# A change to a kernel

A Trainium2 kernel in raw Bass. Each change is traced through the code before it is run; then its result is given, and at the end why.

## The inputs

From the reference program:

~~~python
D_MODEL = 1024
BATCH = 1
SEQ = 512
DEPTH = 1
D_CONV = D_MODEL
CONV_K = 3
HEAD_DIM = 64
N_HEADS = D_MODEL // HEAD_DIM
N_KV_HEADS = 4
GROUP = N_HEADS // N_KV_HEADS
D_ATTN = N_HEADS * HEAD_DIM
D_KV = N_KV_HEADS * HEAD_DIM
WINDOW = 128
BLOCK = 128
ROPE_THETA = 10000.0
D_FF = 2816
N_MOD = 9
EPS = 1e-6
ADA_INIT = 0.5
NEG_INF = -1e30
IN_SPLITS = [D_CONV, D_CONV, D_CONV, D_ATTN, D_KV, D_KV, D_MODEL, D_MODEL]
IN_OFFSETS = [int(o) for o in np.cumsum(IN_SPLITS)[:-1]]
D_IN = int(sum(IN_SPLITS))
MIX_WIDTH = D_MODEL
NSA_WIDTH = MIX_WIDTH // 2
NSA_HEAD_DIM = 64
NSA_HEADS = NSA_WIDTH // NSA_HEAD_DIM
NSA_KV_HEADS = 2
NSA_GROUP = NSA_HEADS // NSA_KV_HEADS
NSA_KV_WIDTH = NSA_KV_HEADS * NSA_HEAD_DIM
CMP_STRIDE = 16
CMP_BLOCK = 2 * CMP_STRIDE
CMP_HIDDEN = 4 * NSA_HEAD_DIM
SEL_BLOCK = 64
N_SELECT = 16
WINDOW_2 = 512
Q_BLOCK = 128
FORCED_SCORE = 1.0e4
MLSTM_WIDTH = MIX_WIDTH - NSA_WIDTH
MLSTM_HEADS = 4
MLSTM_V_DIM = MLSTM_WIDTH // MLSTM_HEADS
def setup_inputs(seed=0):
    out = dict(first_inputs(seed))
    for name, value in second_inputs(seed + 1).items():
        if name != "x":
            out[name + "_2"] = value
    return out
def setup_inputs(seed=0):
    import zlib
    import numpy as np
    out = dict(_drawn_inputs(seed))
    spreads = {}
    factors = {'g_ffn1': 4.738,
     'sinks': 8.0,
     'g_ffn2': 4.909,
     'cmp_pos_k_2': 52.788,
     'cmp_pos_v_2': 7.582,
     'conv_b_2': 6.631,
     'mlstm_norm_2': 3.897,
     'mix_norm_post_2': 3.607,
     'xattn_norm_pre_2': 4.443,
     'mem_norm_2': 2.742,
     'xattn_norm_post_2': 13.285,
     'ffn_norm_pre_2': 11.202,
     'ffn_norm_post_2': 22.535}
    for name, (base, spread) in spreads.items():
        noise = np.random.default_rng([zlib.crc32(name.encode()), seed]).standard_normal(out[name].shape)
        drawn = base * np.exp(spread * noise) if base else spread * noise
        out[name] = __import__('jax').numpy.asarray(drawn.astype(out[name].dtype))
    for name, factor in factors.items():
        out[name] = (out[name] * factor).astype(out[name].dtype)
    return out
~~~

## The kernel

This version passes the check below. Parts that the changes do not touch are left out, as marked.

~~~python
from contextlib import ExitStack
import numpy as np
import concourse.bass as bass
from concourse import mybir
F32 = mybir.dt.float32
F32R = mybir.dt.float32r
ALU = mybir.AluOpType
ACT = mybir.ActivationFunctionType
AX = mybir.AxisListType.X
P = 128
S = 512
D = 1024
DT = D // P
NT = S // P
FF = 2816
FT = FF // P
MEM = 256
HD = 64
NEG = -1e30
EPS = 1e-6
THIRDS = (8, 8, 6)
BLOCK = P * DT * 2 * P
SECTIONS = (("ffn1", 34), ("conv", 12), ("zconv", 8), ("q", 4), ("k", 1), ("v", 1), ("za", 4),
            ("attnproj", 4), ("out1", 4), ("ffn2", 34), ("kvc", 1), ("misc", 1), ("vv", 1), ("kk", 1), ("nqa", 1),
            ("mq", 1), ("cmpk", 2), ("mk", 1), ("cmpv", 2), ("nqb", 1), ("mo", 2), ("mv", 2), ("out2", 4),
            ("memk", 4),
            ("memv", 4), ("xq", 4), ("xo", 4), ("ffn3", 34))
AT, NB = {}, 0
for _name, _n in SECTIONS:
    AT[_name] = NB
    NB += _n
STORED = (1, 0, 2, 3, 4, 6, 12, 13, 7, 14, 15, 5, 10, 11, 8, 9)
CMP = (AT["cmpk"], AT["cmpk"] + 1, AT["cmpv"], AT["cmpv"] + 1)
ADA_BLOCKS = 9 * DT // 2
# ... lines 35 to 40 stand in the diff
    return b + START + 1
def used(b):
    return b + START + 1 - (4 if not isinstance(b, int) else sum(c <= b for c in CMP))
COLS = (("c", 8), ("b_ada", 72), ("g_ffn1", 8), ("g_mix", 8), ("g_ffn2", 8), ("g_final", 8),
        ("conv", 24), ("mixpre", 8), ("mixpost", 8), ("xpre", 8), ("memn", 8), ("xpost", 8),
        ("fpre", 8), ("fpost", 8), ("conv2", 16), ("conv2b", 4), ("mlnorm", 4), ("pos_k", 16),
        ("pos_v", 16), ("sinks", 16), ("gate_bias", 2))
CAT, NCOL = {}, 0
for _name, _n in COLS:
    CAT[_name] = NCOL
    NCOL += _n
CONSTS = (("ident", 128), ("rot", 128), ("swap", 128), ("tri", 512), ("cos", 512), ("sin", 512),
          ("mask", 256), ("maskT", 128), ("valid", 1))
KAT, NCONST = {}, 0
for _name, _n in CONSTS:
    KAT[_name] = NCONST
    NCONST += _n
NDIST = S + P
class Joined:
    def __init__(self, first, second):
        self.first, self.second = first, second
    def __getitem__(self, at):
        rows, t, cut = at
        return (self.first if t < NT else self.second)[rows, t, cut]
class Steps:
    def __init__(self, sem, names):
        self.sem, self.names, self.given = sem, names, 0
# ... lines 68 to 74 left out
def build(nc, ten):
    ctx = ExitStack()
    with ctx:
        def sem(name):
            return ctx.enter_context(nc.semaphore(name))
# ... lines 80 to 107 left out
        raw = [sb(f"raw{k}", [P, DT, 256]) for k in range(2)]
# ... lines 109 to 111 left out
        w_lo = [sb(f"w_lo{k}", [P, DT, 256], F32R) for k in range(2)]
# ... lines 113 to 247 left out
            vx = alloc(s, "vx", [P, 2, D])
            mt = alloc(s, "mt", [P, DT, MEM])
            mem32 = [alloc(s, f"mem32_{k}", [P, MEM]) for k in range(2)]
            with ExitStack() as t:
                sc3 = [*(alloc(t, f"sc3_{k}", [P, 2, 256]) for k in range(2)), normed2[0]]
                pt3 = [alloc(t, "pt3", [P, 2, 256]), normed2[1]]
        ada_slots += ada_raw
        assert len(ada_slots) == ADA_FIRST
        scratch = nc.dram_tensor("bias_rows", (8, P, NDIST), F32, kind="Internal").ap()
        def col(name, i=0, n=1):
            return cols[:, CAT[name] + i:CAT[name] + i + n]
        def const(name, n=None):
            width = dict(CONSTS)[name] if n is None else n
            return consts[:, KAT[name]:KAT[name] + width]
        ident = const("ident")
        s_raw = spare[:]
        t_high_of, t_low_of = {1: t_hi, 2: t_hi3}, {1: t_lo, 2: t_lo3}
        s_high_of, s_low_of = {1: s_hi, 2: s_hi3}, {1: s_lo, 2: s_lo3}
        t_raw_of, t1_raw_of = {1: t_raw, 2: t_raw3}, {1: t1_raw, 2: t1_raw3}
        full_of = {1: act_full, 2: act_full3}
        kept = nc.dram_tensor("kept_x", (P, 6 * S), F32, kind="Internal").ap()
        x_in, cols_in, consts_in, w2_in = sem("x_in"), sem("cols_in"), sem("consts_in"), sem("w2_in")
        ident_in = sem("ident_in")
        ada_first_in = [sem(f"ada_first_in{b}") for b in range(ADA_FIRST)]
# ... lines 272 to 277 stand in the diff
        ada_step, ada_sum = sem("ada_step"), sem("ada_sum")
        ada_zero = sem("ada_zero")
        half_low = sem("half_low")
        quarter_ready, ada_turned, ada_folded = sem("quarter_ready"), sem("ada_turned"), sem("ada_folded")
        filled, v_step = sem("filled"), sem("v_step")
        c_ready, mods_ready = sem("c_ready"), sem("mods_ready")
        sq_ready, sumsq_step = sem("sq_ready"), sem("sumsq_step")
        ms_ready, root_ready = sem("ms_ready"), sem("root_ready")
        rinv_ready, rstd_ready = sem("rinv_ready"), sem("rstd_ready")
        normed_ready, act32_ready, act_ready = sem("normed_ready"), sem("act32_ready"), sem("act_ready")
        gsq_ready, gsum_step, twosum_ready = sem("gsq_ready"), sem("gsum_step"), sem("twosum_ready")
        final_ready = sem("final_ready")
        xsum_ready, xprod_ready = sem("xsum_ready"), sem("xprod_ready")
        froot_ready, frinv_ready, fnorm_ready = sem("froot_ready"), sem("frinv_ready"), sem("fnorm_ready")
        scaled_ready = sem("scaled_ready")
        x_ready, mem_hi, mem_ready = sem("x_ready"), sem("mem_hi"), sem("mem_ready")
        silu_ready, hid_ready = sem("silu_ready"), sem("hid_ready")
        early_used, early_hi, early_lo = sem("early_used"), sem("early_hi"), sem("early_lo")
        first_hi, second_quarter = sem("first_hi"), sem("second_quarter")
        relb_ready, brow_sum, brow_copied = sem("relb_ready"), sem("brow_sum"), sem("brow_copied")
        brow_out = sem("brow_out")
        table_in = sem("table_in")
        cgate_ready, sig_ready, merged_ready = sem("cgate_ready"), sem("sig_ready"), sem("merged_ready")
        merged_hi = sem("merged_hi")
# ... lines 302 to 327 left out
        ma = Steps(sem("mlstm_act"), ["exp", "ln", "aT", "em", "nmax0", "nmax1"] + [
# ... lines 329 to 331 left out
            + ["square2", "square3", "root"] + [f"hi{h}" for h in heads4])
# ... lines 333 to 444 left out
        def _(sp):
            def load(p, k, stored=None):
                at = 2 * p + k if stored is None else stored
                src = ten["weights"][bass.ds(at * BLOCK, BLOCK)]
                sp.dma_start(raw[k][:].rearrange("p t n -> p (t n)"),
                             src.rearrange("(p n) -> p n", p=P)).then_inc(raw_in[k], 16)
            def next_load(p, k, stored=None):
                sp.wait_ge(split_lo, 2 * p + k - 1)
                load(p, k, stored)
            def load_ada(b, k):
                src = ten["ada"][bass.ds(b * BLOCK, BLOCK)]
                sp.dma_start(ada_raw[k][:].rearrange("p t n -> p (t n)"),
                             src.rearrange("(p n) -> p n", p=P)).then_inc(ada_in[k], 16)
# ... lines 458 to 460 left out
            def load_first(b):
                sp.dma_start(ada_slots[b][:].rearrange("p u n -> p (u n)"),
                             ten["ada"][b * BLOCK:(b + 1) * BLOCK].rearrange("(p n) -> p n", p=P)) \
                    .then_inc(ada_first_in[b], 16)
            for u in range(2):
                sp.dma_start(rel[64 * u:64 * u + 32, :], ten["rel"]).then_inc(rel_in, 16)
            sp.dma_start(selector[64:97, :], ten["selector"]).then_inc(sel_in, 16)
            sp.dma_start(x[:], ten["x"]).then_inc(x_in, 16)
            load_first(0)
            load_first(1)
            sp.dma_start(ident, ten["consts"][:, 0:P]).then_inc(ident_in, 16)
# ... lines 472 to 483 left out
            sp.dma_start(consts[:, P:], ten["consts"][:, P:]).then_inc(consts_in, 16)
            for e, name in enumerate(("w2k", "w2v")):
                sp.dma_start(w2[:, e], ten[name].rearrange("(i p) n -> p i n", p=P)).then_inc(w2_in, 16)
# ... lines 487 to 508 left out
            for i, (h, m, n) in enumerate(TAIL_OUT):
                sp.wait_ge(x_ready, 3 * DT + i + 1)
                sp.dma_start(ten["out"][:, m:m + n, token_half(h)],
# ... lines 512 to 514 left out
        def _(pe):
# ... lines 516 to 524 left out
            def first_block_fm(p, k, rounded, ready, offset=0):
                b = 2 * p + k
                pe.wait_ge(split_lo, b + 1)
                pe.wait_ge(block_used, b + 1 - offset)
                for t in range(DT):
                    cuts = [slice(u * P, u * P + P) for u in range(2)]
                    pe.wait_ge(act32_ready, rounded + t + 1)
                    for u in range(2):
                        out = ps[:, 2 * k + u, :]
                        mm(out, w_hi[k][:, t, cuts[u]], act_hi[:, t, :], t == 0, False)
                        mm(out, w_lo[k][:, t, cuts[u]], act_hi[:, t, :], False, False)
# ... lines 536 to 540 left out
            def block_fm(p, k, sources, ready=None, tiles=DT, n=S, offset=0, between=None,
                         first_half=None):
                b = 2 * p + k
                if first_half is None:
                    pe.wait_ge(split_lo, b + 1)
# ... lines 546 to 548 left out
                for t in range(tiles):
                    if first_half is not None and t == 4:
                        pe.wait_ge(split_lo, b + 1)
# ... lines 552 to 555 left out
                    for u in range(2):
                        hi, lo = sources[u]
                        cut = slice(u * P, u * P + P)
                        out = ps[:, 2 * k + u, 0:n]
                        mm(out, w_hi[k][:, t, cut], hi[:, t, 0:n], t == 0, False)
                        mm(out, w_hi[k][:, t, cut], lo[:, t, 0:n], False, False)
                        last = mm(out, w_lo[k][:, t, cut], hi[:, t, 0:n], False, t == tiles - 1)
                last.then_inc(block_done, 1)
            def block_by_halves(b, offset):
                k = b % 2
                for t in range(DT):
# ... lines 567 to 569 left out
                    if t == 4:
                        pe.wait_ge(split_lo, b + 1)
                    for u in range(2):
# ... lines 573 to 576 left out
                        last = mm(out, w_lo[k][:, t, cut], act_hi[:, t, :], False, t == DT - 1)
                last.then_inc(block_done, 1)
            def seven_products(p, k, idx, offset):
# ... lines 580 to 584 left out
                w, s2, ahi, alo = (w_hi[k], w_lo[k]), (s_hi[k], s_lo[k]), act_hi, act_lo
# ... lines 586 to 601 left out
                pe.wait_ge(split_lo, b + 1)
# ... lines 603 to 612 left out
            def last_block(b, hi, lo, tiles=DT, offset=0, begin=None):
                k = b % 2
                pe.wait_ge(split_lo, b + 1)
                pe.wait_ge(block_used, used(b) - START)
                for u in range(2):
                    cut = slice(u * P, u * P + P)
                    out = ps[:, 2 * k + u, :]
                    for t in range(tiles):
# ... lines 621 to 625 left out
                        mm(out, w_hi[k][:, t, cut], hi[:, t, :], t == 0, False)
                        mm(out, w_hi[k][:, t, cut], lo[:, t, :], False, False)
                        last = mm(out, w_lo[k][:, t, cut], hi[:, t, :], False, t == tiles - 1)
                    last.then_inc(block_done if u else half_done, 1)
                halves[0] += 1
            def block_tm(p, k, hi, lo, tokens=NT, offset=0, between=None):
                b = 2 * p + k
                pe.wait_ge(split_lo, b + 1)
                pe.wait_ge(block_used, b + 1 - offset)
                for i in range(tokens):
# ... lines 636 to 639 left out
                    for t in range(DT):
                        mm(out, hi[:, t, cut], w_hi[k][:, t, :], t == 0, False)
                        mm(out, lo[:, t, cut], w_hi[k][:, t, :], False, False)
                        last = mm(out, hi[:, t, cut], w_lo[k][:, t, :], False, t == DT - 1)
# ... lines 644 to 650 left out
            def add_columns(src, blocks=NT, stop=False):
                for i in range(blocks):
                    last = mm(ps[:, 4, i:i + 1], src[:, i * P:i * P + P], ones[:, 0:1], False,
# ... lines 654 to 749 left out
            def two_blocks(b0, base, offset, rounded=40):
                for t in range(DT + 1):
                    for k, tile in ((0, t), (1, t - 1)):
                        if not 0 <= tile < DT:
                            continue
                        if tile == 0:
                            pe.wait_ge(split_lo, b0 + k + 1)
                            pe.wait_ge(block_used, b0 + k + 1 - offset)
                        pe.wait_ge(act32_ready, rounded + tile + 1)
                        for u in range(2):
# ... lines 760 to 762 left out
                            mm(out, w_lo[k][:, tile, cut], act_hi[:, tile, :], False, False)
# ... lines 764 to 786 left out
            def token_tail(b, tiles):
                def products(k, u, h, first=0, end=tiles):
                    cut = slice(u * P, u * P + P)
                    out, tokens = tail_bank(k, u, h), token_half(h)
                    for t in range(first, end):
                        mm(out, w_hi[k][:, t, cut], hid_hi[:, t, tokens], t == 0, False)
                        mm(out, w_hi[k][:, t, cut], hid_lo[:, t, tokens], False, False)
                        last = mm(out, w_lo[k][:, t, cut], hid_hi[:, t, tokens], False, t == tiles - 1)
                    return last
                def sums(h, src, stop=False):
                    for i in range(2):
                        at = 2 * h + i
                        last = mm(ps[:, 4, at:at + 1], src[:, i * P:i * P + P], ones[:, 0:1], False, stop and i == 1)
# ... lines 800 to 812 left out
                for k in range(2):
                    pe.wait_ge(split_lo, b + k + 1)
# ... lines 815 to 836 left out
            def ffn(idx, b0, act_base, offset=0, begin=None, paired=False, tail=False):
                src = [(act_hi, act_lo)] * 2
# ... lines 839 to 841 left out
                for third, n in enumerate(THIRDS):
                    s = (b0 + 12 * third) // 2
                    for first, end in gu_loops(n, ada):
                        if paired and third == 0:
                            two_blocks(b0, act_base, offset)
                            block_by_halves(b0 + 2, offset)
                            block_fm(s + 1, 1, src, offset=offset)
# ... lines 849 to 852 left out
                        if not paired and third == 0 and first == 0:
                            first_block_fm(s, 0, 8 * (2 * idx), act_base, offset)
                            block_fm(s, 1, src, offset=offset, first_half=2 if idx == 1 else None)
                            first = 1
                        if plain > first:
                            with pe.Fori(first, plain) as i:
                                for k in range(2):
                                    block_fm(s + i, k, src, offset=offset)
# ... lines 861 to 883 left out
            def attention(g0, g1, fill=None, behind=None, ahead=None):
                def part(r):
# ... lines 886 to 888 left out
                    if c == 0 and u == 0:
                        pe.wait_ge(split_lo, b + 1)
# ... lines 891 to 894 left out
                    if AT["mv"] <= b < AT["mv"] + 2:
# ... lines 896 to 898 left out
                        for t in range(4 * (c % 2), 4 * (c % 2) + 4):
                            mm(out, act_hi[:, t, cut], w_hi[k][:, t, :], t == 0, False)
                            mm(out, act_lo[:, t, cut], w_hi[k][:, t, :], False, False)
                            last = mm(out, act_hi[:, t, cut], w_lo[k][:, t, :], False, t == DT - 1)
                    else:
                        cut = slice(u * P, u * P + P)
                        out = ps[:, 7, :]
                        for t in (2 * c, 2 * c + 1):
                            mm(out, w_hi[k][:, t, cut], act_hi[:, t, :], t == 0, False)
                            mm(out, w_hi[k][:, t, cut], act_lo[:, t, :], False, False)
                            last = mm(out, w_lo[k][:, t, cut], act_hi[:, t, :], False, t == DT - 1)
# ... lines 910 to 1091 left out
            ffn(0, AT["ffn1"], 0)
# ... lines 1093 to 1130 left out
            pe.wait_ge(split_lo, AT["misc"] + 1)
            pe.wait_ge(block_used, used(AT["misc"]) - START)
            for t in range(DT):
                mm(ps[:, 2, :], w_hi[1][:, t, 0:P], act_hi[:, t, :], t == 0, False)
                mm(ps[:, 2, :], w_hi[1][:, t, 0:P], act_lo[:, t, :], False, False)
                last = mm(ps[:, 2, :], w_lo[1][:, t, 0:P], act_hi[:, t, :], False, t == DT - 1)
# ... lines 1137 to 1157 left out
            def compress(e):
                wait(cd, f"lo{e}")
                for half in range(2):
                    b = CMP[2 * e + half]
                    pe.wait_ge(split_lo, b + 1)
                    for t in range(DT):
# ... lines 1164 to 1167 left out
                        last = mm(out, cb_hi[e][:, j, :], w_lo[k][:, t, :], False, j == 15)
# ... lines 1169 to 1173 left out
            def query_piece(first, end):
                b = AT["nqb"]
                if first == 0:
                    pe.wait_ge(split_lo, b + 1)
                    pe.wait_ge(block_used, used(AT["mq"]))
                for t in range(first, end):
                    for u in range(2):
# ... lines 1181 to 1184 left out
                        last = mm(out, w_lo[1][:, t, cut], act_hi[:, t, :], False, t == DT - 1)
# ... lines 1186 to 1270 left out
            def piece(b, first, end):
                k = b % 2
                if first == 0:
                    pe.wait_ge(split_lo, b + 1)
                    pe.wait_ge(block_used, used(b) - START)
                for t in range(first, end):
                    if t >= 4:
                        pe.wait_ge(act_ready, 36 + t + 1)
                    for u in range(2):
# ... lines 1280 to 1283 left out
                        last = mm(out, w_lo[k][:, t, cut], mixed_hi[:, t, :], False, t == DT - 1)
# ... lines 1285 to 1326 left out
            def cross_out(u, first, end):
                b = AT["xo"]
                if first == 0 and u == 0:
                    pe.wait_ge(split_lo, b + 1)
                    pe.wait_ge(block_used, used(b - 2))
                cut = slice(u * P, u * P + P)
                for t in range(first, end):
                    pe.wait_ge(out_lo, outs_before[L2] + t + 1)
                    mm(ps[:, u, :], w_hi[0][:, t, cut], act_hi[:, t, :], t == 0, False)
                    mm(ps[:, u, :], w_hi[0][:, t, cut], act_lo[:, t, :], False, False)
                    last = mm(ps[:, u, :], w_lo[0][:, t, cut], act_hi[:, t, :], False, t == DT - 1)
                return last
            attention(L2, L3, behind=cross_out)
            for u in range(2):
                last = cross_out(u, 4, DT)
            last.then_inc(block_done, 1)
            for q in (1, 2):
                block_fm(AT["xo"] // 2 + q // 2, q % 2, act, offset=4)
            last_block(AT["xo"] + 3, act_hi, act_lo, begin=begin_three_stats)
            three_stats()
            ffn(2, AT["ffn3"], 52, offset=4, paired=True, tail=True)
        @block.scalar
        def _(act):
            norms = [0]
            count = {"normed": 0, "half": 0}
            def fn(out, in_, func=ACT.Copy, **kw):
# ... lines 1353 to 1359 stand in the diff
                    for half in range(2):
# ... lines 1361 to 1366 stand in the diff
                    hi((b + 1) // 2, (b + 1) % 2)
            def squares(t, src, n=S):
                nn = norms[0]
                if t == 0:
                    if nn:
                        act.wait_ge(ms_ready, nn)
                    fn(sumsq[:, 0:n], src, ACT.Square).then_inc(sq_ready, 1)
                    norms[0] += 1
                    return
                nn -= 1
                if t == DT - 2:
                    fn(warm[:], eps[:, 0:1], ACT.Sqrt)
                if t >= 3 or nn:
                    act.wait_ge(sumsq_step, 5 * nn + max(0, t - 2))
                fn(square[t % 2][:, 0:n], src, ACT.Square).then_inc(sq_ready, 1)
            def take_root(blocks=NT):
                act.wait_ge(ms_ready, norms[0])
                fn(root[:, 0:blocks], ps[:, 4, 0:blocks], ACT.Sqrt, bias=eps[:, 0:1],
                   scale=1.0 / D).then_inc(root_ready, 1)
            def prenorm(shift=None, first=0, end=DT, after=None, full=None):
                for t in range(first, end):
                    if after is not None and t:
                        after(t - 1)
                    act.wait_ge(normed_ready, count["normed"] + 1)
# ... lines 1391 to 1409 left out
            def ffn_seven(idx, b0, source):
                t_hi, t_raw, t1_raw = t_high_of[idx], t_raw_of[idx], t1_raw_of[idx]
                s_hi = s_high_of[idx]
                def high_half(b, half):
# ... lines 1414 to 1420 left out
                    fn(w_hi[k][:, tiles, :], raw[k][:, tiles, :]).then_inc(split_hi if half else early_hi, 1)
                def high(b):
# ... lines 1423 to 1427 left out
                    fn(w_hi[k][:], raw[k][:]).then_inc(split_hi, 1)
# ... lines 1429 to 1446 left out
                if idx == 2:
                    high_half(b0 + 2, 0)
                    fn(warm[:], eps[:, 0:1], ACT.Silu)
                for third, n in enumerate(THIRDS):
                    b = b0 + 12 * third
# ... lines 1452 to 1481 left out
            def gained_squares(t, source, name="g_final", use=0):
                scale = col(name, t)
                if t == 0:
                    fn(gsum[:], source, ACT.Square, scale=scale).then_inc(gsq_ready, 1)
                elif t < DT - 2:
                    if t >= 3:
                        act.wait_ge(gsum_step, 5 * use + t - 2)
                    fn(gsquare[t % 2][:], source, ACT.Square, scale=scale).then_inc(gsq_ready, 1)
            def token_tail(b0, tiles):
                def gain_y(m, h=None):
                    cut = slice(0, S) if h is None else token_half(h)
                    fn(tail_gain[:, m, cut], y[:, m, cut],
                       scale=col("fpost", m)).then_inc(tail_gained, 1)
# ... lines 1495 to 1498 left out
                def half_root(h):
                    act.wait_ge(ms_ready, norms[0] + h)
                    fn(root[:, 2 * h:2 * h + 2], ps[:, 4, 2 * h:2 * h + 2], ACT.Sqrt, bias=eps[:, 0:1],
                       scale=1.0 / D).then_inc(root_ready, 1)
                act.wait_ge(block_used, used(b0))
# ... lines 1504 to 1507 left out
                hi_next(b0 + 1)
                act.wait_ge(raw_in[1], 16 * ((b0 + 3) // 2 + 1))
                act.wait_ge(block_done, b0 + 4)
                fn(w_hi[1][:, 0:tiles, :], raw[1][:, 0:tiles, :]).then_inc(split_hi, 1)
                fn(warm[:], eps[:, 0:1], ACT.Sqrt)
                act.wait_ge(block_used, used(b0 + 1))
                for t in (2, 3):
                    squares(t, y[:, t, :])
                act.wait_ge(tail_used, 1)
                square_half(0, 4, 0)
                for t in (2, 3):
                    gain_y(t)
                for t in (4, 5):
                    gain_y(t, 0)
                act.wait_ge(tail_used, 2)
                square_half(1, 6, 0)
                for t in (6, 7):
                    gain_y(t, 0)
                half_root(0)
                act.wait_ge(tail_used, 3)
                square_half(2, 4, 1)
                for t in (4, 5):
                    gain_y(t, 1)
                for u in range(2):
                    act.wait_ge(tail_used, 4 + u)
                    square_half(3, 6 + u, 1, u, 1)
                    gain_y(6 + u, 1)
                half_root(1)
            def ffn(b0, source, gained=False, second_split=False, tail=False):
                for third, n in enumerate(THIRDS):
# ... lines 1538 to 1544 stand in the diff
                    for k in range(2 * peeled):
                        step(0, k)
                    with act.Fori(peeled, n // 2) as i:
                        for k in range(2):
                            step(i, k)
                    s += n // 2
# ... lines 1551 to 1557 stand in the diff
                        residual_squares(2 * s, source, gained=gained)
            def residual_squares(b0, source, gained=False, prepared=False):
                for q in range(4):
                    b = b0 + q
                    if q or not prepared:
                        hi_next(b)
                    if q == 3:
                        count["half"] += 1
                        act.wait_ge(half_used, count["half"])
                        squares(6, source[:, 6, :])
                    act.wait_ge(block_used, used(b))
                    for t in (2 * q, 2 * q + 1):
                        if t != 6:
                            squares(t, source[:, t, :])
                        if gained is True:
                            gained_squares(t, source[:, t, :])
                        elif gained:
                            gained_squares(t, source[:, t, :], gained, 1)
            def attention(g0, g1, fill=None, ahead=None):
                def exps(g, heads=(0, 1)):
                    act.wait_ge(biased, g + 1)
                    nk = nkeys(g)
                    if items[g][0] == "local":
                        act.wait_ge(sink_set, g + 1)
                        nk += 1
                    for a in heads:
                        last = fn(sc(g)[:, a, 0:nk], sc(g)[:, a, 0:nk], ACT.Exp, scale=-1.0,
# ... lines 1585 to 1603 left out
                def hi_quarter(r):
                    m, quarter = divmod(r, 8)
                    if quarter < 4:
# ... lines 1607 to 1611 left out
                        last = fn(w_hi[k][:, cut, :], raw[k][:, cut, :])
                        if quarter == 3:
                            last.then_inc(split_hi, 1)
# ... lines 1615 to 1630 left out
                if items[g0][0] == "sparse":
# ... lines 1632 to 1635 left out
                    for a in range(g0, g1, 3):
# ... lines 1637 to 1665 left out
                        if items[a] == ("sparse", 2, 3, 0):
                            act.wait_ge(block_used, used(AT["mo"] + 1))
                            fn(mo[:], mo[:], ACT.Tanh, scale=0.5).then_inc(ca.sem, ca.one("mo"))
# ... lines 1669 to 1676 left out
            act.dma_start(cols[:], ten["cols"]).then_inc(cols_in, 16)
            act.dma_start(selector[0:33, :], ten["selector"]).then_inc(sel_in, 16)
            act.wait_ge(cols_in, 16)
            fn(c_act[:], col("c", 0, DT), ACT.Silu).then_inc(c_ready, 1)
            def bias_rows(pair):
                act.wait_ge(brow_sum, pair + 1)
                for u in range(2):
                    k = 4 * (pair % 2) + 2 * u
                    fn(biasrow[2 * pair + u][:], ps[:, k:k + 2, :].rearrange("p a n -> p (a n)")[:, 0:NDIST],
                       scale=-1.0).then_inc(brow_copied, 1)
# ... lines 1687 to 1700 left out
            for u in range(2):
                half = slice(4 * u, 4 * u + 4)
                fn(w_hi[0][:, half, :], raw[0][:, half, :]).then_inc(split_hi if u else first_hi, 1)
            def second_hi(t):
                if t == 0:
                    act.wait_ge(raw_in[1], 16)
                if t < 4:
                    pair = slice(2 * t, 2 * t + 2)
                    fn(w_hi[1][:, pair, :], raw[1][:, pair, :]).then_inc(split_hi if t == 3 else second_quarter, 1)
            act.wait_ge(mods_ready, 1)
            prenorm(mods[:, 0:8], after=second_hi)
            ffn(AT["ffn1"], x, second_split=True)
# ... lines 1713 to 1724 left out
            with act.Fori(0, 4) as i:
                for k in range(2):
                    hi(AT["zconv"] // 2 + i + k, 1 - k)
# ... lines 1728 to 1734 left out
            for r in range(5):
# ... lines 1736 to 1742 left out
                fn(unrot[b % 2][:], ps[:, 2 * (b % 2):2 * (b % 2) + 2, :],
                   scale=-HD ** -0.5 if r < 4 else 1.0).then_inc(unrot_ready, 1)
# ... lines 1745 to 1767 left out
            fn(root[:], twosum[:], ACT.Sqrt, scale=1.0 / D).then_inc(root_ready, 1)
# ... lines 1769 to 1793 left out
            fn(nq_hi[:, 0:2, :], ps[:, 0:2, :], scale=-HD ** -0.5).then_inc(qk_hi, 1)
# ... lines 1795 to 1826 left out
            fn(nq_hi[:, 2:4, :], ps[:, 2:4, :], scale=-HD ** -0.5).then_inc(qk_hi, 1)
            def negated(h, bank):
                wait(mp, f"max{h}")
                fn(nmax[h][:], ps[:, bank, :], scale=-1.0).then_inc(ma.sem, ma.one(f"nmax{h}"))
# ... lines 1831 to 1876 left out
            for h in heads4:
                wait(md, f"m{h}")
                fn(act_hi[:, 4 + h, :], num[:, h, :]).then_inc(ma.sem, ma.one(f"hi{h}"))
            act.wait_ge(act_ready, 44)
            act.dma_start(mt[:], ten["mem"]).then_inc(mem_in, 16)
# ... lines 1882 to 1917 left out
            for q in range(4):
# ... lines 1919 to 1922 left out
                fn(qx_hi[:, pair, :], ps[:, 2 * (q % 2):2 * (q % 2) + 2, :],
                   scale=-MEM ** -0.5).then_inc(qk_hi, 1)
            attention(L2, L3)
            residual_squares(AT["xo"], y, gained="xpost")
            hi((AT["ffn3"] + 1) // 2, 1)
            take_root()
            act.wait_ge(twosum_ready, 2)
            fn(root[:, NT:], twosum[:, NT:], ACT.Sqrt, bias=eps[:, 0:1], scale=1.0 / D).then_inc(froot_ready, 1)
            prenorm(full=act_full3)
            act.wait_ge(x_ready, 3 * DT)
            act.dma_start(kept, x[:, 0:6, :].rearrange("p t n -> p (t n)")).then_inc(x_kept, 16)
            ffn_seven(2, AT["ffn3"], y)
        @block.gpsimd
        def _(pool):
            for t in range(1, DT - 2):
                pool.wait_ge(sq_ready, t + 1)
                if t > 1:
                    pool.wait_ge(sumsq_step, t - 1)
                nc.gpsimd.tensor_tensor(sumsq[:], sumsq[:], square[t % 2][:], ALU.add).then_inc(sumsq_step, 1)
            for t in range(4):
                pool.wait_ge(split_hi if t == 3 else second_quarter, 2 if t == 3 else t + 1)
                pair = slice(2 * t, 2 * t + 2)
                if t == 3:
                    pool.wait_ge(split_lo, 1)
                ins = nc.gpsimd.tensor_tensor(w_lo[1][:, pair, :], raw[1][:, pair, :],
# ... lines 1948 to 1953 stand in the diff
                pool.wait_ge(scores_ready, g + 1)
                if g >= 3:
                    pool.wait_ge(turned, g - 2)
                nc.gpsimd.tensor_copy(sc(g)[:, :, nk:nk + 1],
                                      negsink[:, 2 * j:2 * j + 2].unsqueeze(2)).then_inc(sink_set, 1)
            def sum_square(t):
                pool.wait_ge(sq_ready, DT * XPRE_NORM + t + 1)
                if t > 1:
                    pool.wait_ge(sumsq_step, 5 * XPRE_NORM + t - 1)
                nc.gpsimd.tensor_tensor(sumsq[:], sumsq[:], square[t % 2][:], ALU.add).then_inc(sumsq_step, 1)
            def residual(t):
                pool.wait_ge(scaled_ready, t + 1)
                nc.gpsimd.tensor_tensor(x[:, t, :], x[:, t, :], normed[t % 2], ALU.add).then_inc(x_ready, 1)
            for t in range(4):
                residual(t)
            sum_square(1)
            sum_square(2)
            for t in (4, 5):
                residual(t)
            sum_square(3)
            sum_square(4)
            sum_square(5)
            b = AT["ffn3"] + 1
            pool.wait_ge(split_hi, b + 1)
            pool.wait_ge(split_lo, b)
            for t in range(4):
                pair = slice(2 * t, 2 * t + 2)
                ins = nc.gpsimd.tensor_tensor(w_lo[1][:, pair, :], raw[1][:, pair, :],
                                              w_hi[1][:, pair, :].bitcast(F32), ALU.subtract)
            ins.then_inc(split_lo, 1)
        @block.vector
        def _(dve):
# ... lines 1986 to 1994 left out
            def lo(p, k):
                dve.wait_ge(split_hi, 2 * p + k + 1)
                if isinstance(p, int) and 2 * p + k == AT["misc"]:
                    for half in range(2):
                        last = v.tensor_tensor(gate_target(w_lo[k], half), gate_columns(raw[k], half),
                                               gate_target(w_hi[k], half).bitcast(F32), ALU.subtract)
                    last.then_inc(split_lo, 1)
                    return
                v.tensor_tensor(w_lo[k][:], raw[k][:], w_hi[k][:].bitcast(F32),
                                ALU.subtract).then_inc(split_lo, 1)
            def lo_halves(b):
                k = b % 2
                dve.wait_ge(split_hi, b + 1)
                for u, ready in enumerate((half_low, split_lo)):
                    half = slice(4 * u, 4 * u + 4)
                    v.tensor_tensor(w_lo[k][:, half, :], raw[k][:, half, :],
                                    w_hi[k][:, half, :].bitcast(F32), ALU.subtract).then_inc(ready, 1)
            def lo_next(b):
                if b + 1 < NB:
                    lo((b + 1) // 2, (b + 1) % 2)
# ... lines 2015 to 2114 left out
            def final_updates(b0, gate, third=2, gained=False, prepared=False):
                for q in range(4):
                    b = b0 + q
# ... lines 2118 to 2168 left out
            def first_low(u):
                dve.wait_ge(split_hi if u else first_hi, 1)
                half = slice(4 * u, 4 * u + 4)
                ins = v.tensor_tensor(w_lo[0][:, half, :], raw[0][:, half, :],
                                      w_hi[0][:, half, :].bitcast(F32), ALU.subtract)
                if u == 1:
                    ins.then_inc(split_lo, 1)
# ... lines 2176 to 2180 left out
            def gain(i, scale, name):
                return v.scalar_tensor_tensor(out=gains[:, i, :], in0=mods[:, 8 * scale:8 * scale + 8],
                                              scalar=1.0, in1=col(name, 0, DT), op0=ALU.add,
                                              op1=ALU.mult)
            def token_tail(b0, tiles):
# ... lines 2186 to 2218 left out
                update(b0 // 2, 0, 0, None, 2)
                add_squares(1)
                lo_next(b0 + 1)
                update(b0 // 2, 1, 2, None, 2)
                dve.wait_ge(split_hi, b0 + 4)
                v.tensor_tensor(w_lo[1][:, 0:tiles, :], raw[1][:, 0:tiles, :],
                                w_hi[1][:, 0:tiles, :].bitcast(F32), ALU.subtract).then_inc(split_lo, 1)
# ... lines 2226 to 2242 left out
                add_half(0, 4, third)
                add_half(0, 6, fourth)
                invert_half(1)
                first = scale_half(1, 0)
                for m in (2, 4):
                    second = scale_half(1, m)
                    add_half(1, m - 2, first)
                    first = second
                second = scale_half(1, 6)
                add_half(1, 4, first)
                add_half(1, 6, second, 1)
                add_half(1, 7, second, 1)
            def ffn(b0, gate, ada=False, gained=False, second_split=False, tail=False):
                offset = 4 if gate is None else 0
                groups = iter(range(2, 9) if ada else [])
                for third, n in enumerate(THIRDS):
                    s = (b0 + 12 * third) // 2
                    per = 2
                    steps = count["step"]
                    for first, end in gu_loops(n, ada):
                        g = next(groups, None)
                        if g is not None:
                            ada_start(g)
# ... lines 2266 to 2272 stand in the diff
                            v.tensor_tensor(prod[k][:], silu[k][:], ps[:, 2 * k + 1, :],
                                            ALU.mult).then_inc(block_used, 1)
                            dve.wait_ge(block_used, b + START + 1 - offset)
                            at = slice(2 * i + k, 2 * i + k + 1) if isinstance(i, int) else bass.ds(2 * i + k, 1)
                            hi_tile = hid_hi[:, at, :].rearrange("p a n -> p (a n)")
                            lo_tile = hid_lo[:, at, :].rearrange("p a n -> p (a n)")
                            v.tensor_scalar(hi_tile, prod[k][:], 1.0, None,
                                            ALU.mult).then_inc(v_step, 1)
                            dve.wait_ge(v_step, steps + per * i + k + 1)
                            v.tensor_tensor(lo_tile, prod[k][:], hi_tile.bitcast(F32),
                                            ALU.subtract).then_inc(hid_ready, 1)
                        peeled = int(second_split and third == 0 and first == 0)
                        for k in range(2 * peeled):
                            if k == 1:
                                dve.wait_ge(split_lo, b0 + 2)
                            step(0, k)
                        with dve.Fori(first + peeled, end) as i:
                            for k in range(2):
                                step(i, k)
                        if g is not None:
                            ada_fold(g)
                    count["step"] += per * (n // 2)
                    count["silu"] += n
                    s += n // 2
                    if ada and third == 0:
                        modulation(2, 3)
                        link(v.tensor_scalar(gains[:, 3, :], mods[:, 16:24], 0.5, None, ALU.mult))
                    if third < 2:
                        g = next(groups, None)
                        if g is not None:
# ... lines 2303 to 2309 stand in the diff
                        if g is not None:
                            ada_fold(g)
                    elif tail:
                        token_tail(2 * s, n)
                    else:
                        final_updates(2 * s, gate, gained=gained)
            def ffn_seven(idx, b0, gate):
                t_hi, t_lo = t_high_of[idx], t_low_of[idx]
                s_hi, s_lo = s_high_of[idx], s_low_of[idx]
                t_raw, t1_raw, act_full = t_raw_of[idx], t1_raw_of[idx], full_of[idx]
                sums = 4 * idx - 4
                def low_half(b, half):
                    k = b % 2
                    tiles = slice(4 * half, 4 * half + 4)
                    dve.wait_ge(split_hi if half else early_hi, b + 1 if half else 1)
                    v.tensor_tensor(w_lo[k][:, tiles, :], raw[k][:, tiles, :],
                                    w_hi[k][:, tiles, :].bitcast(F32),
                                    ALU.subtract).then_inc(split_lo if half else early_lo, 1)
                def low(b):
                    p, k = divmod(b, 2)
                    dve.wait_ge(split_hi, b + 1)
                    ins = v.tensor_tensor(w_lo[k][:], raw[k][:], w_hi[k][:].bitcast(F32), ALU.subtract)
                    if b not in SEVEN:
                        ins.then_inc(split_lo, 1)
                def low_mixed(b):
                    if b in SEVEN:
                        k = b % 2
                        dve.wait_ge(s_high, nth(b) + 1)
                        dve.wait_ge(t_low, sums + (3 if b == b0 + 4 else 4))
                        v.tensor_tensor(s_lo[k][:], s_raw, s_hi[k][:].bitcast(F32),
                                        ALU.subtract).then_inc(split_lo, 1)
                def mix_weights(b):
# ... lines 2342 to 2349 left out
                    dve.wait_ge(split_lo, b)
                    v.tensor_tensor(mixed[:, 1], raw[k][:, 0:4, gate], raw[k][:, 0:4, up],
                                    ALU.subtract).then_inc(s_step, 1)
                    dve.wait_ge(s_step, first + 1)
                    v.tensor_tensor(raw[k][:, 0:4, up], raw[k][:, 0:4, up], raw[k][:, 4:8, up],
                                    ALU.add).then_inc(s_step, 1)
                    dve.wait_ge(s_step, first + 2)
                    v.tensor_tensor(mixed[:, 0], raw[k][:, 0:4, up], raw[k][:, 0:4, gate],
                                    ALU.subtract).then_inc(s_step, 1)
                    dve.wait_ge(s_step, first + 3)
                    v.tensor_tensor(mixed[:, 2], raw[k][:, 4:8, gate], mixed[:, 0],
# ... lines 2361 to 2401 left out
                if idx == 1:
                    lo_halves(b0 + 1)
                    activation_sums()
                else:
                    low_half(b0 + 2, 0)
                    activation_sums()
                    dve.wait_ge(split_lo, b0 + 2)
                for third, n in enumerate(THIRDS):
                    b = b0 + 12 * third
# ... lines 2411 to 2444 left out
            def attention(g0, g1, fill=None, take_half=None, ahead=None):
# ... lines 2446 to 2490 left out
                def fill_step(r):
                    m, u, c = fill_half(r)
                    if u == 1 and c < 2:
                        p, k = divmod(fill + m + 1, 2)
                        if c == 0:
                            dve.wait_ge(split_hi, 2 * p + k + 1)
                        cut = slice(4 * c, 4 * c + 4)
                        last = v.tensor_tensor(w_lo[k][:, cut, :], raw[k][:, cut, :],
                                               w_hi[k][:, cut, :].bitcast(F32), ALU.subtract)
                        if c == 1:
                            last.then_inc(split_lo, 1)
# ... lines 2502 to 2597 left out
            ffn(AT["ffn1"], gains[:, 3], ada=True, second_split=True)
# ... lines 2599 to 2638 left out
            with dve.Fori(0, 4) as i:
                for k in range(2):
                    lo(AT["zconv"] // 2 + i + k, 1 - k)
# ... lines 2642 to 2723 left out
            def take(b, out, scale=None):
                lo_next(b)
                dve.wait_ge(block_done, done(b))
                if scale is None:
                    ins = v.tensor_copy(out, banks(b))
                else:
                    ins = v.tensor_scalar(out, banks(b), scale, None, ALU.mult)
# ... lines 2731 to 2769 left out
            def take_low(b, target, n, scale):
                dve.wait_ge(block_done, done(b))
                dve.wait_ge(qk_hi, 5 + n)
                v.scalar_tensor_tensor(out=target, in0=banks(b), scalar=scale[0],
                                       in1=scale[1].bitcast(F32), op0=ALU.mult,
                                       op1=ALU.subtract).then_inc(block_used, 1)
            def blocks_of(e):
# ... lines 2777 to 2780 left out
                for parity in range(2):
                    half = slice(64 * parity, 64 * parity + 64)
                    for a in range(2):
                        src = (kvc if a == parity else kvs)[half, e, :] \
                            .rearrange("p (c j s) -> p j c s", j=8, s=2)
                        for up in range(2):
                            pos = col("pos_k" if e == 0 else "pos_v", 8 * up, 8)[half, :]
                            last = v.tensor_tensor(
                                cb[half, 8 * up:8 * up + 8, 31 * a:31 * a + 31],
                                src[:, :, up:up + 31, parity],
                                pos.unsqueeze(2).to_broadcast([64, 8, 31]), ALU.add)
                last.then_inc(cd.sem, cd.one(f"cb{e}"))
            def blocks_low(e):
                wait(ca, f"hi{e}")
                v.tensor_tensor(cb_lo[e][:], cb[:], cb_hi[e][:].bitcast(F32),
                                ALU.subtract).then_inc(cd.sem, cd.one(f"lo{e}"))
# ... lines 2797 to 2913 left out
            def mlstm_low(h):
                wait(ma, f"hi{h}")
# ... lines 2916 to 3164 left out
def constants():
# ... lines 3166 to 3171 left out
    for m in range(P):
        d = m % HD
        src = m + HD // 2 if d < HD // 2 else m - HD // 2
        rot[src, m] = -1.0 if d < HD // 2 else 1.0
# ... lines 3176 to 3199 left out
def kernel(**inputs):
# ... lines 3201 to 3203 left out
    arrays = {
# ... lines 3205 to 3207 left out
        "weights": weight_blocks(a),
# ... lines 3209 to 3216 left out
    ten = {name: nc.dram_tensor(f"in_{name}", value.shape, F32, kind="ExternalInput").ap()
           for name, value in arrays.items()}
    ten["out"] = nc.dram_tensor("result", (P, DT, S), F32, kind="ExternalOutput").ap()
    build(nc, ten)
# ... lines 3221 to 3223 left out
~~~

## The check

Each version is built for the chip and then run in the instruction-level simulator with its race detector on. The run must end, and the outputs must be finite and agree with the reference within bounds. A version can fail by a data race, a semaphore race, a deadlock, NaN or inf, wrong values, a read of memory that it has not written, or a refusal by the build. The simulator fills memory that was never written with NaN and refuses most reads of bytes that still belong to an earlier tile.

## Change 1, to the kernel above

~~~diff
--- before.py
+++ after.py
@@ -35,6 +35,7 @@
 ADA_FIRST = 8
 WARM = 3
 START = 2
+SUMMED = range(2, 31)
 XPRE_NORM = 6
 SCORE_BANKS = (0, 1, 4, 5)
 def done(b):
@@ -272,6 +273,7 @@
         sel_in, rel_in, mem_in = sem("sel_in"), sem("rel_in"), sem("mem_in")
         raw_in = [sem("raw_in0"), sem("raw_in1")]
         split_hi, split_lo = sem("split_hi"), sem("split_lo")
+        split_neg, low_in = sem("split_neg"), sem("low_in")
         block_done, block_used = sem("block_done"), sem("block_used")
         half_done, half_used = sem("half_done"), sem("half_used")
         ada_in = [sem("ada_in0"), sem("ada_in1")]
@@ -1353,7 +1355,7 @@
                 return nc.scalar.activation(out, in_, func, **kw)
             def wait(steps, name):
                 act.wait_ge(steps.sem, steps.at(name))
-            def hi(p, k):
+            def hi(p, k, summed=False):
                 act.wait_ge(raw_in[k], 16 * (p + 1))
                 act.wait_ge(block_done, 2 * p + k + 1)
                 if isinstance(p, int) and 2 * p + k == AT["misc"]:
@@ -1361,6 +1363,8 @@
                         last = fn(gate_target(w_hi[k], half), gate_columns(raw[k], half))
                     last.then_inc(split_hi, 1)
                     return
+                if summed:
+                    fn(w_lo[k][:], raw[k][:], scale=-1.0).then_inc(split_neg, 1)
                 fn(w_hi[k][:], raw[k][:]).then_inc(split_hi, 1)
             def hi_next(b):
                 if b + 1 < NB:
@@ -1538,7 +1542,7 @@
                     s = (b0 + 12 * third) // 2
                     def step(i, k):
                         if not (second_split and third == 0 and isinstance(i, int) and i + k == 0):
-                            hi(s + i + k, 1 - k)
+                            hi(s + i + k, 1 - k, summed=True)
                         act.wait_ge(block_done, 2 * (s + i) + k + START + 1)
                         fn(silu[k][:], ps[:, 2 * k, :], ACT.Silu).then_inc(silu_ready, 1)
                     peeled = int(second_split and third == 0)
@@ -1551,7 +1555,7 @@
                     if third < 2:
                         with act.Fori(0, 2) as i:
                             for k in range(2):
-                                hi(s + i + k, 1 - k)
+                                hi(s + i + k, 1 - k, summed=True)
                     elif tail:
                         token_tail(2 * s, n)
                     else:
@@ -1948,6 +1952,16 @@
                                               w_hi[1][:, pair, :].bitcast(F32), ALU.subtract)
                 if t == 3:
                     ins.then_inc(split_lo, 1)
+            for b in SUMMED:
+                k = b % 2
+                pool.wait_ge(split_neg, b - SUMMED[0] + 1)
+                src = ten["weights"][b * BLOCK:(b + 1) * BLOCK]
+                nc.gpsimd.dma_start(w_lo[k][:].rearrange("p t n -> p (t n)"), src.rearrange("(p n) -> p n", p=P),
+                                    accum_op=ALU.add).then_inc(low_in, 16)
+                pool.wait_ge(split_hi, b + 1)
+                pool.wait_ge(low_in, 16 * (b - SUMMED[0] + 1))
+                pool.wait_ge(split_lo, b)
+                pool.sem_inc(split_lo, 1)
             for g in range(L1):
                 ph, j, n, br = items[g]
                 nk = nkeys(g)
@@ -2266,7 +2280,8 @@
                         def step(i, k):
                             b = 2 * (s + i) + k
                             if not (second_split and third == 0 and isinstance(i, int) and i + k == 0):
-                                lo(s + i + k, 1 - k)
+                                if b0 != AT["ffn1"]:
+                                    lo(s + i + k, 1 - k)
                             if g is not None:
                                 ada_block(g, i - first, k)
                             dve.wait_ge(silu_ready, count["silu"] + 2 * i + k + 1)
@@ -2303,7 +2318,6 @@
                             ada_start(g)
                         with dve.Fori(0, 2) as i:
                             for k in range(2):
-                                lo(s + i + k, 1 - k)
                                 if g is not None:
                                     ada_block(g, i, k)
                                 update(s + i, k, 4 * i + 2 * k, gate, third)
~~~

### Trace

1. The diff in order.
 - `SUMMED = range(2, 31)`: 29 block numbers.
 - New semaphores `split_neg`, `low_in`.
 - ACT `hi(..., summed)`: writes `-raw[k]` into `w_lo[k]`, increments `split_neg`, then writes `w_hi[k]` as before.
 - ACT `ffn.step` and the `third < 2` loop call it with `summed=True`.
 - Pool: for each of the 29 blocks, one accumulating DMA from `ten["weights"]` into `w_lo[k]`, three waits, and `sem_inc(split_lo)`.
 - DVE `step`: `lo` is skipped for ffn1.
 - DVE `third < 2` loop: `lo` is removed.

2. Does the ACT set of blocks equal SUMMED? Third 0 has s=0 and one peeled pair. `step(0,0)` skips; `step(0,1)` is `hi(1,0)`, block 2. The Fori from 1 to 4 gives i=1: blocks 3 and 4; i=3: blocks 7 and 8. With s=4 the second loop gives 9, 10, 11, 12. Third 1 has s=6: 13 to 20, then s=10: 21 to 24. Third 2 has s=12, n=6: i=0 gives 25 and 26, i=2 gives 29 and 30. So blocks 2..30 are covered, 29 increments of `split_neg`, matching `b - SUMMED[0] + 1` from 1 to 29. The parity `1 - k` is b%2 each time: block 2 goes to `w_lo[0]`, block 3 to `w_lo[1]`.

3. Is the arithmetic right? `w_lo` and `w_hi` are F32R, so ACT's `scale=-1.0` copy gives the rounded negative, which is -w_hi under a sign-symmetric rounding. Adding raw F32 leaves raw - w_hi, the former low part. The source slice `b*BLOCK:(b+1)*BLOCK`, viewed as `(p n)`, is the same one `load` uses with at = 2p+k. `stored` matters only where the loader passes it; the loader calls for these blocks are left out. The sizes agree: P rows of 2048 elements.

4. Is the DMA legal? The destination is F32R and the source F32. The Trainium skill's DMA page ties cast and accumulate to the GpSimd queue, and this DMA is issued there. The destination names each element once. The skill does not say whether accumulation into float32r is accepted, so a small doubt stays on the build.

5. Does the accumulate race with another access to `w_lo[k]`? ACT writes it after `block_done >= 2p+k+1`. PE's `block_done` for block b stands at b+START+1 = b+3, so for block 4 the value 5 means block 2 is finished, and block 2 was the last reader of `w_lo[0]`. The pool issues only after `split_neg` reaches the count of this block, an increment attached to the ACT instruction. It then waits `low_in` at 16 times the count, with one DMA in flight at a time, so the full count means landed data. `pool.wait_ge(split_hi, b + 1)` covers `w_hi`. The access is ordered as long as the marks on `split_lo` arrive in block order.

6. Is `raw[k]` overwritten too early? `next_load` for block b waits `split_lo >= b-1`, the mark of block b-2. The pool gives that mark after split_hi of b-2, which follows both ACT reads of raw. It holds as long as marks arrive in block order, which is the next question.

7. Beginning of the hand-over on `split_lo`. DVE's `first_low` gives 1, pool gives 2 after `pool.wait_ge(split_lo, 1)` before its last piece. Block 2 then waits `split_lo >= 2`, and pool gives 3. Block 3 waits 3, and so on. DVE keeps `dve.wait_ge(split_lo, b0 + 2)` in the peeled step, harmless now. No other engine increments `split_lo` while ffn1's blocks 2..29 are marked, as far as the printed calls show. The start of the sequence is sound.

8. End of the hand-over. Pool marks block 30, taking `split_lo` from 30 to 31. The next block, 31, is not in SUMMED: DVE's `final_updates(30, ...)` handles it, with `lo_next` giving `lo(15, 1)`. Its printed wait is `dve.wait_ge(split_hi, 32)` and nothing on `split_lo`. Before the change one engine, DVE, marked both 30 and 31, so queue order kept them in sequence. Now two engines mark them. What orders DVE's mark after pool's?
 - `split_hi >= 32` comes from ACT's `hi(15, 1)` in `residual_squares(30, ...)`, which waits `raw_in[1]` and `block_done >= 32`.
 - `block_done` 32 is block 29's (29+3). PE's block 29 needs only `split_lo >= 30`.
 - raw for block 31 needs `split_lo >= 30`, block 29's mark, too.
 - DVE's last step, b=29, waits `silu_ready` and `block_used`, again block 29.
 None of these depends on `low_in` of block 30.

9. The bad schedule in numbers. ACT writes -raw and w_hi for block 30 (`split_neg` 29, `split_hi` 31). Pool's DMA for block 30 is in flight. PE finishes block 29, `block_done` is 32. ACT does w_hi of block 31, `split_hi` 32. DVE subtracts into `w_lo[1]` and increments `split_lo` from 30 to 31. PE's block 30 wait, `split_lo >= 31`, is met by block 31's mark, and PE would read `w_lo[0]` during the accumulate. On the other schedule pool's mark meets it. Thus two unordered increments from different engines can meet one wait.

10. Could unseen lines close it? The body of `final_updates` after `b = b0 + q` is left out. If it took the product of block 30 before calling `lo_next(30)`, `block_done` 33 would order the marks. The printed ACT counterpart calls `hi_next(b)` first and only then waits `block_used`. The DVE signature likewise carries `prepared`, pointing at `lo_next` ahead of the update. The exact DVE line cannot be seen, and that limits certainty.

11. Deadlock check. Pool for block b waits on ACT's marks for b and its own mark for b-1. ACT for b waits on PE's b-2. PE's b-2 needs pool's b-2. No cycle appears. The later pool work, `sink_set` and residuals, follows block 30 only.

12. Weighing. Values and `w_lo` accesses for blocks 2..29 are ordered. The weak place is the change of marker from pool (30) back to DVE (31) on `split_lo`, which lacks the wait seen at the opposite hand-over. In a likely timing the DMA finishes during block 29's long matmuls, so wrong values are less likely than a report from the race detector. The forecast is a semaphore race on `split_lo`, with a data race on `w_lo[0]` as its consequence and a build refusal of the accumulate as the smaller alternative.

Verdict before the run: it fails with a semaphore race (chance of passing: 14 in 100).

### Result

The version failed with a semaphore race.

~~~text
SemaphoreRace: DVE (I-12830) increments semaphore 119:split_lo from 31 to 32 and is not ordered after SP (I-16075)'s wait for it >= 31, which can be met by Pool (I-11837) (incremented it to 31) and also by this update: on hardware the wait may pass after either.
~~~

## Trying a fix

Steps 8 and 9 found this: Pool marks block 30 (`split_lo` 31), DVE marks block 31 (32), unordered. The message names SP's wait for 31, likely block 32's `next_load`, instead of PE's. DVE needs a wait for 31 before `final_updates`, mirroring Pool's opening wait.

~~~diff
--- before.py
+++ after.py
@@ -2327,4 +2327,5 @@
                         token_tail(2 * s, n)
                     else:
+                        dve.wait_ge(split_lo, 2 * s + 1)
                         final_updates(2 * s, gate, gained=gained)
             def ffn_seven(idx, b0, gate):
~~~

In the last third `s` is 15, so DVE waits for 31 and its increment to 32 follows Pool's, which both SP's and PE's waits count. Pool's mark of 30 needs ACT's copy, `block_done` 31 and its DMA, none of which waits on DVE's later work, so no cycle appears. The remaining risk is a fault behind this one, in the values left by the accumulate or in an unprinted user of `split_lo`. Chance of passing: 85 in 100.

The patched version passed the check.

The run confirms that the two marks are now ordered; the patched version passed the check but was not run on a chip. The wait cures the fault. It gives up DVE's overlap of the low part of block 31 with the accumulating DMA of block 30. `then_inc` ties that increment to the subtraction itself, so no wait can stand between the two as `lo` is written. The whole of the change stays.

## Why change 1 failed

A wait for at least a count may leave out a later increment safely if that increment is ordered after the wait, or after the increments that the wait counted. DVE's mark of block 31 had neither order. Before the change DVE made both marks, and its queue order protected them.

A chip could be harmed (not run). SP's load alone looks harmless, since ACT has finished with `raw[0]` by `split_hi` 32 and the accumulating DMA reads DRAM. But PE's block 30 could start while that DMA still writes `w_lo[0]`. The Trainium skill's DMA page says data has landed only at the full completion count.

The trace in hindsight. The forecast was right. Step 8 decided it by asking what orders DVE's mark for block 31 after Pool's for block 30, and finding only block 29's events. One count is off: step 1 gives Pool three waits per block, but the code has four, since `pool.wait_ge(split_neg, ...)` stands before the DMA and three waits follow it. The forecast does not rest on that count.

Step 9 follows PE's wait, while the message names SP's, whose threshold formula stands in step 6. Step 10 rested on the left-out body of `final_updates` and guessed from ACT's counterpart that the next block's low part comes before the update; the message confirms that no order existed.

The patched version keeps the accumulation into F32R that step 4 doubted and the rounded negative that step 3 assumed. The build accepted it and the simulator's values stayed within the bounds. Neither was run on a chip.

To carry over. When a change moves some increments of a counting semaphore to another engine, check both hand-overs. The first increment after each switch of engine must be ordered after the other engine's last one, or else after each wait that does not count it but that it could help to meet.
